# A change to a kernel

A Trainium2 kernel in raw Bass. Each change is traced through the code before it is run; then its result is given, and at the end why.

## The inputs

From the reference program:

~~~python
D_MODEL = 1024
BATCH = 1
SEQ = 512
DEPTH = 2
EPS = 1e-6
ROPE_THETA = 500000.0
Q_BLOCK = 128
D_FF = 2816
NEG_BIG = -1e30
FORCE_SCORE = 1e9
A_HEADS = 6
A_Q_RANK = 192
A_KV_RANK = 128
A_NOPE = 64
A_ROPE = 32
A_V = 64
B_HEADS = 6
B_KV_GROUPS = 2
B_HPG = B_HEADS // B_KV_GROUPS
B_DH = 64
B_ROT = B_DH // 4
CMP_LEN = 32
CMP_STRIDE = 16
SLC_LEN = 64
SLC_TOPN = 16
WINDOW = 512
C_HEADS = 4
C_DH = 32
C_ROT = C_DH // 4
MIX_WIDTH = A_HEADS * A_V + B_HEADS * B_DH + C_HEADS * 2 * C_DH
A_COLS = A_Q_RANK + A_KV_RANK + A_ROPE
B_COLS = B_HEADS * B_DH + 6 * B_KV_GROUPS * B_DH + 3 * B_HEADS
C_COLS = 3 * C_HEADS * 2 * C_DH
IN_COLS = A_COLS + B_COLS + C_COLS
DEPTH_2 = 1
D_MIX = D_MODEL
ATTN_HEAD_DIM = 64
ATTN_HEADS = (D_MIX // 2) // ATTN_HEAD_DIM
ATTN_WIDTH = ATTN_HEADS * ATTN_HEAD_DIM
DILATED_PATTERNS = ((128, 1), (512, 4), (2048, 16))
ALIBI_MAX_BIAS = 8.0
HGRN_KEY_DIM = 128
HGRN_VAL_DIM = 128
HGRN_HEADS = (D_MIX - ATTN_WIDTH) // HGRN_VAL_DIM
def setup_inputs(seed=0):
    out = dict(first_inputs(seed))
    for name, value in second_inputs(seed + 1).items():
        if name != "x":
            out[name + "_2"] = value
    return out
def setup_inputs(seed=0):
    import zlib
    import numpy as np
    out = dict(_drawn_inputs(seed))
    spreads = {}
    factors = {'ffn1_norm': 3.199,
     'mla_q_norm': 8.0,
     'mla_kv_norm': 5.676,
     'nsa_pe_k': 7.491,
     'diff_lk2': 2.71,
     'diff_sub_norm': 3.958,
     'ffn2_norm': 3.801,
     'norm1_w_2': 3.356,
     'attn_q_norm_w_2': 7.552,
     'attn_k_norm_w_2': 8.0,
     'hgrn_lb_fwd_2': 7.317,
     'hgrn_lb_bwd_2': 8.0,
     'hgrn_out_norm_w_2': 5.171,
     'norm2_w_2': 4.223}
    for name, (base, spread) in spreads.items():
        noise = np.random.default_rng([zlib.crc32(name.encode()), seed]).standard_normal(out[name].shape)
        drawn = base * np.exp(spread * noise) if base else spread * noise
        out[name] = jnp.asarray(drawn.astype(out[name].dtype))
    for name, factor in factors.items():
        out[name] = (out[name] * factor).astype(out[name].dtype)
    return out
~~~

## The kernel

This version passes the check below. Parts that the changes do not touch are left out, as marked.

~~~python
import math
import numpy as np
import concourse.bass as bass
from concourse import mybir
F32 = mybir.dt.float32
F32R = mybir.dt.float32r
BF16 = mybir.dt.bfloat16
I32 = mybir.dt.int32
ALU = mybir.AluOpType
ACT = mybir.ActivationFunctionType
AX = mybir.AxisListType
P = 128
D = 1024
T = 512
LAYERS = 2
KC = D // P
NT = T // P
D_FF = 2816
FFN_ITEMS = D_FF // P
EPS = 1e-6
THETA = 500000.0
NEG = -1e30
A_HEADS, A_QR, A_NOPE, A_ROPE = 6, 192, 64, 32
# ... lines 24 to 27 left out
CMP_LEN, CMP_STRIDE = 32, 16
N_CMP = (T - CMP_LEN) // CMP_STRIDE + 1
# ... lines 30 to 46 left out
MIX_ITEMS = 13
# ... lines 48 to 57 left out
COL_SUB = 96
# ... lines 59 to 63 left out
N_ROWS = ROW_OUT + H_DK + 32
C_ID, C_BLK, C_TRI = 0, 128, 256
# ... lines 66 to 81 left out
    for at, period, first, half in ((C_RA, P, 64, 16), (C_RB, 64, 0, 8), (C_RC, 32, 0, 4)):
# ... lines 83 to 87 left out
        last = np.arange(N_CMP) * CMP_STRIDE + CMP_LEN - 1
        c[:, C_CMP + i * N_CMP:C_CMP + (i + 1) * N_CMP] = np.where(last[None] <= (i * P + p)[:, None], 0, NEG)
    c[:, C_ROWM] = p >= CMP_LEN - 1
    for n, (period, first, rot) in enumerate(((P, 64, A_ROPE), (64, 0, B_ROT), (32, 0, C_ROT))):
# ... lines 92 to 97 left out
    mult = np.zeros(dist.shape)
# ... lines 99 to 109 left out
class Count:
    def __init__(self):
        self.at, self.own, self.reg, self.rate, self.mark = {}, {}, None, {}, {}
# ... lines 113 to 117 left out
    def next(self, sem, n=1, lag=0):
        self.at[sem.name] = self.at.get(sem.name, 0) + n
        return self.value(sem, self.at[sem.name] - lag)
    def skip(self, sem, n=1):
        self.at[sem.name] = self.at.get(sem.name, 0) + n
    def one(self, sem, n=1):
        self.own[sem.name] = self.own.get(sem.name, 0) + n
        return n
    def made(self, sem, lag=0):
        return self.value(sem, self.own.get(sem.name, 0) - lag)
# ... lines 128 to 137 left out
def program(nc, ffn_w, mix_w, second_w, moe_w, x_in, pos_in, cols_in, rows_in, const_in, const2_in, out):
# ... lines 139 to 154 left out
    rows = sb("rows", N_ROWS)
# ... lines 156 to 159 left out
    rms = sb("rms", T)
# ... lines 161 to 167 left out
    bank = [banks[:, b] for b in range(8)]
    def new(*names):
        made = [nc.alloc_semaphore(n) for n in names]
        return made if len(names) > 1 else made[0]
# ... lines 172 to 181 left out
    hid_ready, turned, gu_high = new("hid_ready", "turned", "gu_high")
    down_high_ready, x_high, x_split, cleared, rest_split, y_high, aff_copied = new("down_high_ready", "x_high", "x_split", "cleared", "rest_split", "y_high", "aff_copied")
    piece_high, piece_split = new("piece_high", "piece_split")
    prod_ready, taken_act, taken_dve = new("prod_ready", "taken_act", "taken_dve")
    rot_ready, cos_done, rope_done = new("rot_ready", "cos_done", "rope_done")
    fold_ready, fold_copied, fold_split = new("fold_ready", "fold_copied", "fold_split")
# ... lines 188 to 194 stand in the diff
    keys_ready, diag_mm, diag_put, head_mm, head_out = new("keys_ready", "diag_mm", "diag_put", "head_mm", "head_out")
    logit_ready, logit_max, logit_exp, aff_ready = new("logit_ready", "logit_max", "logit_exp", "aff_ready")
    affT_ready, slotT_ready, slot_ready = new("affT_ready", "slotT_ready", "slot_ready")
# ... lines 198 to 202 left out
    cst = lambda at, n=1, r=slice(0, P): const[r, at:at + n]
    ident = cst(C_ID, P)
    ident16, tri16 = mask16[:, 0:P], mask16[:, P:2 * P]
    cmp16 = lambda i: mask16[:, 2 * P + i * N_CMP:2 * P + (i + 1) * N_CMP]
    col = lambda at, r=slice(0, P): cols[r, at:at + 1]
# ... lines 208 to 210 left out
    QB, KB = chunks(9728, 3), chunks(11264, 4)
    VB = view(13312, NT * 256, a=NT)
    GATE = view(14336, NT * 18, a=NT)
    KCMP, VCMP, HID = view(14408, N_CMP), view(14440, 2 * 64, a=2), view(14568, 2 * N_CMP, a=2)
    QC, KCc = chunks(14640, 2), chunks(15664, 2)
    VC = view(16688, NT * 256, a=NT)
    assert 16688 + 1024 <= 18432
    LAM, CB = small[:, 0:4], small[:, 4:8]
# ... lines 219 to 222 left out
    MIXED_HI, MIXED_LO = h_lo, h_hi
# ... lines 224 to 232 left out
    TURN, VALUES = 3, 4
# ... lines 234 to 287 left out
        return dict(terms=terms, p0=p0, rows=rows_, n=n, dst=dst, scale=scale, need=need, free=free, add=add, piece=piece)
    FRESH_HI = rounded("fresh_hi", "mix", 14336, 4096).rearrange("p (b n) -> p b n", b=2)
    def piece(item, at, width, c0, n, jobs, fresh=2, turns=2):
        cut = lambda a: a[:, item % SLOTS, 0:KC * width].rearrange("p (k n) -> p k n", k=KC)[:, :, c0:c0 + n]
# ... lines 292 to 299 left out
    def feats(outs, v_hi=h_hi, v_lo=h_lo, add=False):
        return lambda hi, lo: [job([t for k in range(KC) for t in in_parts(hi[:, k, c:c + p0 + m], lo[:, k, c:c + p0 + m], v_hi[:, k, :], v_lo[:, k, :])],
                                   p0, m, T, dst, scale, add=add) for c, m, dst, p0, scale in outs]
# ... lines 303 to 311 left out
    def pieces(plan, width, item, at, fresh=2, turns=2):
# ... lines 313 to 333 left out
        r, at = [], 0
# ... lines 335 to 351 left out
    def project_out(b, hi=MIXED_HI, lo=MIXED_LO):
        r, at = [], 0
        for n, width in enumerate((384, 384, 256)):
            plan = [(c, min(256, width - c), feats([(P * j, P, x[:, 3 * n + c // P + j], 0, None) for j in range(min(2, (width - c) // P))],
                                                   hi, lo, add=True)) for c in range(0, width, 256)]
# ... lines 357 to 359 left out
    def project_second(b):
# ... lines 361 to 363 left out
        r, at = [], 0
        for n in range(11):
            if n < 6:
                plan = [(0, 256, toks(256, [tok[n][:, i] for i in range(NT)])), (256, 128, take(1))]
            else:
                plan = [(0, 256, take(2))] + ([(256, 128, take(1))] if n < 10 else [])
            r += pieces(plan, 384 if n < 10 else 256, b + n, at, turns=3)
# ... lines 371 to 407 stand in the diff
            for m in (2 * n, 2 * n + 1):
                s = slice(64 * (m % 2), 64 * (m % 2) + 64)
# ... lines 410 to 424 stand in the diff
        return [dict(src=[x[:, k] for k in range(KC)], dst=[h[:, k] for k in range(KC)], gain=[col(at + k) for k in range(KC)],
                     rows=[P] * KC, ones=ones, width=D)]
    def norm_final():
        return [dict(norm_x(COL_FINAL)[0], dst=[x[:, k] for k in range(KC)])]
    def norm_mla(l):
        a = COL_MLAQ + 2 * l
        return [dict(src=[CQ[:, 0], CQ[0:64, 1]], dst=[CQ[:, 0], CQ[0:64, 1]], gain=[col(a), col(a + 1, slice(0, 64))],
                     rows=[P, 64], ones=ones, width=A_QR),
# ... lines 433 to 462 left out
    per_layer = 2 * FFN_ITEMS + MIX_ITEMS
# ... lines 464 to 469 left out
    def release(sem_, n):
        counts[sem_.name] = counts.get(sem_.name, 0) + n
# ... lines 472 to 488 left out
    def _(sp):
# ... lines 490 to 497 left out
        def load_loop(n, src, trips):
            with sp.Fori(1, 1 + trips) as i:
                for r in range(SLOTS):
                    done, v = released[n + r]
                    each = released[n + r + 1][1] - v
                    sp.wait_ge(done, (i - 1) * (SLOTS * each) + v)
# ... lines 504 to 517 left out
        for r in range(SECOND_ITEMS):
            if r == 12:
                sp.wait_ge(attended, LAYERS + 1)
# ... lines 521 to 534 left out
        sp.wait_ge(down_used, LAYERS * 2 * FFN_ITEMS * KC + (N_EXPERTS // 2) * KC)
# ... lines 536 to 538 left out
    def _(pool):
# ... lines 540 to 549 left out
        def low_parts():
            for k in range(KC):
                pool.wait_ge(high_ready, c.next(high_ready))
                pool.tensor_tensor(h_lo[:, k], prob[:, k % 2], h_hi[:, k].bitcast(F32), ALU.subtract).then_inc(low_ready, 1)
        def gemm(jobs, parts):
            for n, q in enumerate([j["piece"] for j in jobs if j["piece"]]):
                if n == 1:
                    parts()
                pool.wait_ge(piece_high, c.next(piece_high))
                pool.tensor_tensor(q["lo"], q["raw"], q["hi"].bitcast(F32), ALU.subtract).then_inc(piece_split, 1)
        def transposed(raw, hi, lo):
# ... lines 561 to 569 stand in the diff
                    by = 2 * (a % 4) + e
                    pool.tensor_scalar(v, v, RDEN[:, by:by + 1], u["gate"][e][i] if u["gate"][e] else 1.0, ALU.mult, ALU.mult).then_inc(scaled_ready, 1)
        def mixed_parts():
            transposed(lambda q: h[:, q] if q < 4 else OT[:, q], lambda q: OT_HI[:, q], lambda q: OT_LO[:, q])
        def ffn(base, norm_stage=False):
            def up_low(n):
                w, s = ring[:, (base + n) % SLOTS, 0:2048], W_UP[:, n % 2]
                pool.wait_ge(w_high, c.next(w_high))
                pool.tensor_tensor(s[:, 1], w, s[:, 0].bitcast(F32), ALU.subtract).then_inc(up_split, 1)
            def down_low(n):
                w, s = ring[:, (base + n) % SLOTS, 2048:3072], W_DOWN[:, n % 2]
                pool.wait_ge(w_high, c.next(w_high))
                pool.tensor_tensor(s[:, 1], w, s[:, 0].bitcast(F32), ALU.subtract).then_inc(down_split, 1)
# ... lines 583 to 601 left out
        for l in range(LAYERS):
# ... lines 603 to 605 left out
            gemm(project_one(b + FFN_ITEMS), low_parts)
# ... lines 607 to 609 left out
            for m in range(A_HEADS):
                pool.tensor_copy(KA[64:96, m], KPE[64:96, 0])
# ... lines 612 to 618 stand in the diff
            ffn(b + FFN_ITEMS + MIX_ITEMS)
        pool.dma_start(table[:, 0:N_CONST2], const2_in).then_inc(second_in, 16)
        pool.wait_ge(second_in, 16)
# ... lines 622 to 628 stand in the diff
            for d in range(2):
                pool.wait_ge(scan_ready, c.next(scan_ready))
                pool.wait_ge(decay_ready, c.next(decay_ready, 0))
                pool.tensor_tensor(pair(DD[d][:, 0], NT), BC[d][:, :, P:P + 1].to_broadcast([P, NT, P]),
                                   cum(d), ALU.subtract).then_inc(diff_ready, 1)
        total_less_cum()
        for m in range(H_HEADS):
            pool.wait_ge(head_mm, c.next(head_mm, 1, lag=1))
            pool.memset(AT, 0.0).then_inc(keys_ready, 1)
            pool.tensor_tensor(KSUM, pair(K2[0][:, m], NT), pair(K2[1][:, m], NT), ALU.add).then_inc(keys_ready, 1)
            for n, w in enumerate(LEVELS):
                for d in range(2):
                    if n == 0:
                        pool.wait_ge(fac_ready, c.next(fac_ready))
                    pool.wait_ge(decay_ready, c.next(decay_ready, 1, lag=4))
                    v = cum(d).rearrange("p i (j w) -> p i j w", w=2 * w)
                    r = w if d else w - 1
                    pool.tensor_tensor(DD[d][:, n % 2].rearrange("p (i j w) -> p i j w", i=NT, w=2 * w), v,
                                       v[:, :, :, r:r + 1].to_broadcast([P, NT, 64 // w, 2 * w]), ALU.subtract).then_inc(diff_ready, 1)
# ... lines 648 to 661 left out
        def moe_step(n, last=False):
            if not last or n + 4 < 16:
# ... lines 664 to 667 left out
                pool.tensor_tensor(lo[:, 1024:POOL_COLS], w[:, 1024:POOL_COLS], hi[:, 1024:POOL_COLS], ALU.subtract).then_inc(up_split, 1)
# ... lines 669 to 679 left out
    def _(act):
# ... lines 681 to 684 left out
        def up_high(base, n):
            arrived(base + n)
            act.activation(W_UP[:, n % 2, 0], ring[:, (base + n) % SLOTS, 0:2048], ACT.Copy).then_inc(w_high, 1)
        def down_high(base, n):
            act.wait_ge(down_ready, c.next(down_ready, KC, lag=2 * KC))
            act.activation(W_DOWN[:, n % 2, 0], ring[:, (base + n) % SLOTS, 2048:3072], ACT.Copy).then_inc(w_high, 1)
        def norm(groups, split=False, after=None, splits=()):
            for g in groups:
# ... lines 693 to 701 left out
                act.activation(rms, rms, ACT.Sqrt).then_inc(rms_ready, 1)
            for k in range(KC if split else 0):
                act.wait_ge(normed, c.next(normed))
                act.activation(h_hi[:, k], prob[:, k % 2], ACT.Copy).then_inc(high_ready, 1)
# ... lines 706 to 709 left out
        def highs(jobs):
            todo = [j["piece"] for j in jobs if j["piece"]]
            def high():
                if todo:
# ... lines 714 to 717 left out
                    act.activation(q["hi"], q["raw"], ACT.Copy).then_inc(piece_high, 1)
# ... lines 719 to 733 left out
        def transposed(dst, high=None):
            for q in range(len(dst)):
# ... lines 736 to 739 left out
                act.activation(dst[q], src, ACT.Copy).then_inc(fold_copied, 1)
        def project_mixed(jobs):
            high = highs(jobs)
            high()
            for q in range(4):
                act.activation(OT_HI[:, q], h[:, q], ACT.Copy).then_inc(fold_copied, 1)
# ... lines 746 to 748 left out
        def ffn(base):
            def silu(n):
                act.wait_ge(gu_ready, c.next(gu_ready, lag=2))
# ... lines 752 to 764 left out
            for n in range(SLOTS * (FFN_TRIPS + 1), FFN_ITEMS):
                silu(n)
                if n + 2 < FFN_ITEMS:
# ... lines 768 to 779 stand in the diff
                        n, by = u["tiles"][e][i]["n"], 2 * (a % 4) + e
                        src = PROBS[:, a % 4, e, 0:n] if u["bias"] is not None else SCORES[a % 2][:, e, 0:n]
# ... lines 782 to 811 stand in the diff
        for n in range(3):
            for q in range(2):
# ... lines 814 to 816 left out
        for l in range(LAYERS):
# ... lines 818 to 832 left out
            act.activation(LAM[:, 0:2], LAM[:, 0:2], ACT.Exp).then_inc(for_dve, 1)
# ... lines 834 to 837 left out
            for part in range(2):
                for g in range(B_GROUPS):
                    s = slice(64 * g, 64 * g + 64)
                    act.wait_ge(cmp_bias, c.next(cmp_bias))
# ... lines 842 to 848 stand in the diff
            high()
            high()
# ... lines 851 to 853 left out
            c.skip(down_used, (FFN_ITEMS - 1) * KC)
        norm(norm_final(), after=down_used)
        jobs = project_second(base_second)
        high = highs(jobs)
        norm(norm_x(COL_N1), split=True, after=normed, splits=(high, high))
        gemm(jobs, high, ahead=True)
# ... lines 860 to 866 stand in the diff
        for d in range(2):
            act.activation(K2[d], Z[d], ACT.Sigmoid, scale=-1.0).then_inc(step_act, c.one(step_act))
# ... lines 869 to 886 left out
        for m in range(H_HEADS):
            for n, w in enumerate(LEVELS):
                for d in range(2):
# ... lines 890 to 892 left out
                    act.wait_ge(lvl_ready, c.next(lvl_ready, 1, lag=4))
# ... lines 894 to 896 left out
                if n == 0:
                    for d in range(2):
                        act.wait_ge(off_ready, c.next(off_ready))
                        act.activation(AO[d][:, 0:3].rearrange("p i n -> p (i n)"), bank[4 * d][:, 0:384], ACT.Copy)
                        act.activation(AO[d][:, 3:6].rearrange("p i n -> p (i n)"), bank[4 * d + 1][:, 0:384],
                                       ACT.Copy).then_inc(off_copied, 1)
# ... lines 903 to 905 left out
            act.activation(OH[:, :, P * m:P * m + P], bank[7].rearrange("p (i n) -> p i n", i=NT),
                           ACT.Copy).then_inc(head_out, 1)
# ... lines 908 to 911 left out
        norm(norm_x(COL_N2), after=taken_dve)
# ... lines 913 to 923 left out
        def tokens_high(e, slot):
            act.activation(XP[e][:, 0], XIN[:, :, slot], ACT.Copy).then_inc(x_high, 1)
        def moe_gate_high(n):
            act.wait_ge(moe_in[n % MOE_SLOTS], c.next(moe_in[n % MOE_SLOTS], 16))
            act.activation(MOE_UP_HI[:, n % 2, 0:1024], MOE_SLOT[n % MOE_SLOTS][:, 0:1024], ACT.Copy).then_inc(w_high, 1)
        def moe_up_high(n):
            act.activation(MOE_UP_HI[:, n % 2, 1024:2048], MOE_SLOT[n % MOE_SLOTS][:, 1024:2048], ACT.Copy).then_inc(w_high, 1)
# ... lines 931 to 935 left out
        def moe_step(n, i, first=False, last=False):
# ... lines 937 to 974 left out
    def _(pe):
        c = Count()
        mm = nc.tensor.matmul
# ... lines 978 to 991 left out
        def gemm(jobs, split=True, parts=None):
            for n, j in enumerate(jobs):
# ... lines 994 to 999 left out
                if split:
                    taken = (taken_act, taken_dve)[n % 2]
                    pe.wait_ge(taken, c.next(taken, 1, lag=2))
                else:
                    pe.wait_ge(taken_dve, c.next(taken_dve, 1, lag=4))
# ... lines 1005 to 1010 left out
        def transposed(src, of=range(KC)):
            c.skip(fold_copied, KC - len(of))
            for q in of:
                pe.wait_ge(fold_copied, c.next(fold_copied, 1, lag=2))
# ... lines 1015 to 1017 left out
        def ropes(list_):
            for n, (X, R, cos, sin) in enumerate(list_):
                pe.wait_ge(rope_done, c.next(rope_done, 1, lag=4))
                p0, r = X.start_partition(), X.shape[0]
                mm(bank[n % 4][p0:p0 + r, :], R, X, start=True, stop=True).then_inc(rot_ready, 1)
        def ffn(base):
# ... lines 1024 to 1036 left out
            def down(n):
# ... lines 1038 to 1040 left out
                for q in range(KC):
                    pe.wait_ge(down_used, c.next(down_used, 1, lag=4))
                    mm(bank[4 + q % 4], w[:, 0, P * q:P * q + P], g[:, 1], start=True, stop=False)
                    mm(bank[4 + q % 4], w[:, 0, P * q:P * q + P], g[:, 0], start=False, stop=False)
                    mm(bank[4 + q % 4], w[:, 1, P * q:P * q + P], g[:, 0], start=False, stop=True).then_inc(down_ready, 1)
# ... lines 1046 to 1053 left out
                    down(r)
                c.looped(FFN_TRIPS)
            for n in range(SLOTS * (FFN_TRIPS + 1), FFN_ITEMS):
# ... lines 1057 to 1068 stand in the diff
                    pe.wait_ge(probs_ready, max(exps + 2 * (a - 1), 0))
                sides = [t[i] for t in u["tiles"]]
                n, o = sides[0]["n"], SCORES[a % 2]
                wide = 256 if sides[0]["q"].shape[0] <= 64 else T
                for c0 in range(0, n, wide):
                    for e, t in enumerate(sides):
                        c1 = min(c0 + wide, n)
                        last = mm(o[:, e, c0:c1], t["q"], t["k"][:, c0:c1], start=c0 == 0, stop=True, skip_group_check=True)
                for e, t in enumerate(sides):
                    if t["mask"] is not None:
                        m, at = t["mask"]
                        last = mm(o[:, e, at:at + m.shape[1]], ident16, m, start=False, stop=True, skip_group_check=True)
# ... lines 1081 to 1087 stand in the diff
                        last = nc.tensor.transpose(bank[2 + e][0:t["rows"], P * j:P * j + P],
# ... lines 1089 to 1119 stand in the diff
            ffn(b)
            b += FFN_ITEMS
            norm(norm_x(COL_MIX + 8 * l), into=bank[0])
# ... lines 1123 to 1145 left out
            for g in range(B_GROUPS):
                s = slice(64 * g, 64 * g + 64)
                mm(bank[4][s, 64:64 + N_CMP], w[0][s, 2048:2112], HID[s, 0], start=True, stop=True)
# ... lines 1149 to 1155 stand in the diff
            norm(norm_x(COL_FFN2 + 8 * l))
            ffn(b + MIX_ITEMS)
        norm(norm_final(), into=bank[0])
        norm(norm_x(COL_N1))
        gemm(project_second(base_second), parts=low_ready)
        meet(pe, c, "pe")
# ... lines 1162 to 1168 stand in the diff
        for m in range(H_HEADS):
            for d in range(2):
                pe.wait_ge(qk_ready, c.next(qk_ready))
                pe.wait_ge(off_copied, c.next(off_copied, 0))
                pe.wait_ge(lvl_put, c.next(lvl_put, 0))
                for n, (I, J) in enumerate(PAIRS[d]):
# ... lines 1175 to 1177 left out
            for n, w in enumerate(LEVELS):
                for d in range(2):
# ... lines 1180 to 1182 left out
                    pe.wait_ge(lvl_put, c.next(lvl_put, 1, lag=4))
# ... lines 1184 to 1193 left out
            pe.wait_ge(head_out, c.next(head_out, 1, lag=1))
# ... lines 1195 to 1240 left out
        def moe_step(n, i, first=False, last=False):
            j = n + 2
            if not last or j < 16:
# ... lines 1244 to 1251 left out
                for k in range(KC):
                    mm(o, xs[:, 1, k], hi[:, k], start=k == 0, stop=False)
                    mm(o, xs[:, 0, k], hi[:, k], start=False, stop=False)
                    done = mm(o, xs[:, 0, k], lo[:, k], start=False, stop=k == KC - 1)
# ... lines 1256 to 1263 left out
            if n >= 0:
# ... lines 1265 to 1268 left out
                for s in range(2):
# ... lines 1270 to 1272 left out
                    done = mm(bank[3 + s], g[:, 0], lo[:, w], start=False, stop=n == 15)
# ... lines 1274 to 1286 left out
    def _(dve):
        c = Count()
        V = nc.vector
# ... lines 1290 to 1312 left out
        def norm(groups, split=False, sums=bank[7]):
            for g in groups:
                dve.wait_ge(sq_used, c.next(sq_used, len(g["src"])))
                dve.wait_ge(normed, c.made(normed))
                V.tensor_scalar(rms, sums, 1.0 / g["width"], EPS, ALU.mult, ALU.add).then_inc(ms_ready, 1)
                dve.wait_ge(rms_ready, c.next(rms_ready))
                step(V.reciprocal(rms, rms))
                for k, (s, o, gain, r) in enumerate(zip(g["src"], g["dst"], g["gain"], g["rows"])):
                    if split:
                        o = prob[:, k % 2]
                        dve.wait_ge(low_ready, c.next(low_ready, lag=2))
                    V.scalar_tensor_tensor(o, s, gain, rms[0:r, :], ALU.mult, ALU.mult).then_inc(normed, c.one(normed))
# ... lines 1325 to 1338 left out
        def ropes(list_):
            for n, (X, R, cos, sin) in enumerate(list_):
# ... lines 1341 to 1345 left out
                V.tensor_tensor(X, X, t, ALU.add).then_inc(rope_done, c.one(rope_done))
        def hidden_parts(n):
# ... lines 1348 to 1351 left out
            V.tensor_tensor(g[:, 1], GU[:, n % 2], g[:, 0].bitcast(F32), ALU.subtract).then_inc(gu_ready, c.one(gu_ready))
        def add_down(scale):
            for q in range(KC):
                dve.wait_ge(down_ready, c.next(down_ready))
                dve.wait_ge(down_used, c.made(down_used, lag=KC - 1))
                V.scalar_tensor_tensor(x[:, q], bank[4 + q % 4], scale, x[:, q], ALU.mult, ALU.add).then_inc(down_used, c.one(down_used))
        def ffn():
# ... lines 1359 to 1366 left out
                for r in range(SLOTS):
                    both(r)
                c.looped(FFN_TRIPS)
# ... lines 1370 to 1380 stand in the diff
                    if i == 0:
                        for e in range(2):
                            step(V.scalar_tensor_tensor(HB[:, e], table[:, C2_DIST:C2_DIST + 896], -(2.0 ** -(u["bias"] + e + 1)),
                                                        table[:, C2_MULT:C2_MULT + 896], ALU.mult, ALU.add))
                    at = 384 - P * i
                    dve.wait_ge(pT_ready, max(turns + 2 * (a - 3), 0))
# ... lines 1387 to 1389 left out
                    step(V.scalar_tensor_tensor(src[:, 1], SCORES[a % 2][:, 1], E_DH ** -0.5, HB[:, 1, at:at + T], ALU.mult, ALU.add))
                else:
                    dve.wait_ge(scores_ready, c.next(scores_ready))
                V.tensor_reduce(NM[:, 2 * (a % 2):2 * (a % 2) + 2], src, AX.X, ALU.max, negate=True).then_inc(max_ready, 1)
            def reciprocal(a):
                dve.wait_ge(probs_ready, c.next(probs_ready, 2))
# ... lines 1396 to 1444 stand in the diff
            step(V.tensor_tensor(sqv.rearrange("p (i m n) -> p i m n", i=NT, m=heads), v, v, ALU.mult))
            step(V.tensor_reduce(MS16, sqv.rearrange("p (a n) -> p a n", n=n), AX.X, ALU.add))
            V.tensor_scalar(MS16, MS16, 1.0 / n, EPS, ALU.mult, ALU.add).then_inc(for_act, 1)
# ... lines 1448 to 1457 left out
        for l in range(LAYERS):
            lam_init = 0.8 - 0.6 * math.exp(-0.3 * l)
# ... lines 1460 to 1468 left out
            V.tensor_reduce(LAM[:, 0:2], lp.rearrange("p (a n) -> p a n", a=2), AX.X, ALU.add).then_inc(for_act, 1)
# ... lines 1470 to 1484 left out
                    V.tensor_copy(CB[s, part:part + 1], bank[4 + 2 * part + g][s, 32:33]).then_inc(cmp_bias, 1)
            dve.wait_ge(cmp_ready, c.next(cmp_ready))
            V.tensor_copy(KCMP, bank[4][:, 64:64 + N_CMP])
# ... lines 1488 to 1494 stand in the diff
            ffn()
        norm(norm_final(), sums=bank[0])
        norm(norm_x(COL_N1), split=True)
        gemm(project_second(0))
# ... lines 1499 to 1505 stand in the diff
        step(V.tensor_scalar(LBT, LBT, 1.0, None, ALU.add))
        step(V.reciprocal(LB, LBT))
        step(V.tensor_scalar(OMLB, LB, -1.0, 1.0, ALU.mult, ALU.add))
# ... lines 1509 to 1524 left out
        for m in range(H_HEADS):
# ... lines 1526 to 1538 left out
            def product(n, d):
# ... lines 1540 to 1542 left out
                left, right = (q, k[d]) if d else (k[d], q)
                V.tensor_tensor(o[0], halves(left, w)[0], e[0], ALU.mult)
                V.tensor_tensor(o[1], halves(right, w)[1], e[1], ALU.mult).then_inc(lvl_ready, 1)
            def put(n, d):
# ... lines 1547 to 1549 left out
                mask = table[:, at:at + 64].bitcast(I32).rearrange("p (j w) -> p j w", w=w)
# ... lines 1551 to 1629 left out
        def moe_step(n, i, first=False, last=False):
# ... lines 1631 to 1670 left out
def kernel(**inputs):
# ... lines 1672 to 1709 left out
        mixes.append(items([tiled(v) for v in parts] + [mla] + phi + by_columns(wo)))
# ... lines 1711 to 1726 left out
    for l in range(LAYERS):
        cols[:, COL_SUB + l] = np.tile(a["diff_sub_norm"][l], 2)
# ... lines 1729 to 1751 left out
~~~

## The check

Each version is built for the chip and then run in the instruction-level simulator with its race detector on. The run must end, and the outputs must be finite and agree with the reference within bounds. A version can fail by a data race, a semaphore race, a deadlock, NaN or inf, wrong values, a read of memory that it has not written, or a refusal by the build. The simulator fills memory that was never written with NaN and refuses most reads of bytes that still belong to an earlier tile.

## Change 1, to the kernel above

~~~diff
--- before.py
+++ after.py
@@ -188,7 +188,8 @@
     cmp_ready, cmp_bias, cmp_hid = new("cmp_ready", "cmp_bias", "cmp_hid")
     scores_ready, max_ready, probs_ready = new("scores_ready", "max_ready", "probs_ready")
     den_ready, scaled_ready, pT_ready, pT_copied = new("den_ready", "scaled_ready", "pT_ready", "pT_copied")
-    pv_ready, o_high, o_done, attended = new("pv_ready", "o_high", "o_done", "attended")
+    pv_ready, o_high, attended = new("pv_ready", "o_high", "attended")
+    o_done = new("o_done0", "o_done1")
     o_raw, o_squared, o_sums, o_mean, o_root, o_normed = new("o_raw", "o_squared", "o_sums", "o_mean", "o_root", "o_normed")
     scan_ready, fac_ready, qk_ready, off_ready, off_copied = new("scan_ready", "fac_ready", "qk_ready", "off_ready", "off_copied")
     diff_ready, decay_ready, lvl_ready, lvl_mm, lvl_put = new("diff_ready", "decay_ready", "lvl_ready", "lvl_mm", "lvl_put")
@@ -371,37 +372,46 @@
             at += len(plan)
         return r
     def two(sides, to, first=True, last=True, gate=(None, None), bias=None):
-        return dict(tiles=[t for t, _ in sides], vs=[v for _, v in sides], to=to, first=first, last=last, gate=gate, bias=bias, at=0)
-    def in_order(pairs):
+        return dict(tiles=[t for t, _ in sides], vs=[v for _, v in sides], to=to, first=first, last=last, gate=gate, bias=bias)
+    def one_by_one(pairs):
         at = -1
         for u in pairs:
             at += u["first"]
-            u["at"] = at
-        return pairs
+            u["bank"], u["turn"] = at % 2, at // 2
+        return [(u, i) for u in pairs for i in range(NT)]
+    def side_by_side(left, right, turns):
+        for n, stream in enumerate((left, right)):
+            turn = -1
+            for u in stream:
+                turn += u["first"]
+                u["bank"], u["turn"] = n, turn
+        streams = [iter([(u, i) for u in stream for i in range(NT)]) for stream in (left, right)]
+        return [next(streams[s]) for taken in turns for n in range(max(taken)) for s in range(2) if n < taken[s]]
     def causal(q, k, v):
         return [dict(q=q[:, i * P:(i + 1) * P], k=k[:, 0:(i + 1) * P], n=(i + 1) * P, mask=(tri16, i * P),
                      blocks=i + 1, rows=P) for i in range(NT)], [v(j) for j in range(NT)]
-    def mixer_pairs():
-        r = []
+    def mixer_steps():
+        r, side, rest = [], [], []
         for n in range(C_HEADS // 2):
             for comp in range(2):
                 sides = []
                 for m in (2 * n, 2 * n + 1):
                     s = slice(64 * (m % 2) + 32 * comp, 64 * (m % 2) + 32 * comp + 32)
                     sides.append(causal(QC[s, n], KCc[s, n], lambda j, m=m: VC[:, j, 64 * m:64 * m + 64]))
-                r.append(two(sides, 6 + n, comp == 0, comp == 1, ([LAM[:, 3:4]] * NT,) * 2 if comp else (None, None)))
+                side.append(two(sides, 6 + n, comp == 0, comp == 1, ([LAM[:, 3:4]] * NT,) * 2 if comp else (None, None)))
         for j in range(B_HPG):
             gates = lambda w: [[GATE[:, i, 3 * (g * B_HPG + j) + w:3 * (g * B_HPG + j) + w + 1] for i in range(NT)] for g in range(B_GROUPS)]
             half = [slice(64 * g, 64 * g + 64) for g in range(B_GROUPS)]
-            r.append(two([([dict(q=QB[s, j, i * P:(i + 1) * P], k=KCMP[s, :], n=N_CMP, mask=(cmp16(i), 0), blocks=1, rows=N_CMP)
+            rest.append(two([([dict(q=QB[s, j, i * P:(i + 1) * P], k=KCMP[s, :], n=N_CMP, mask=(cmp16(i), 0), blocks=1, rows=N_CMP)
                             for i in range(NT)], [VCMP[0:N_CMP, g, :]]) for g, s in enumerate(half)], 3 + j, True, False, gates(0)))
             for w in (1, 2):
-                r.append(two([causal(QB[s, j], KB[s, 1 + w], lambda t, g=g, w=w: VB[:, t, 128 * (w - 1) + 64 * g:128 * (w - 1) + 64 * g + 64])
+                rest.append(two([causal(QB[s, j], KB[s, 1 + w], lambda t, g=g, w=w: VB[:, t, 128 * (w - 1) + 64 * g:128 * (w - 1) + 64 * g + 64])
                               for g, s in enumerate(half)], 3 + j, False, w == 2, gates(w)))
         for n in range(A_HEADS // 2):
             r.append(two([causal(QA[0:96, m], KA[0:96, m], lambda j, m=m: VA[:, j, 64 * m:64 * m + 64]) for m in (2 * n, 2 * n + 1)], n))
-        return in_order(r)
-    def dilated_pairs():
+        left, right = r[1:] + rest[0:6] + r[0:1], side + rest[6:9]
+        return side_by_side(left, right, [(8, 8), (8, 0), (8, 8), (12, 0), (0, 12)])
+    def dilated_steps():
         r = []
         for n in range(E_HEADS // 2):
             sides = []
@@ -410,15 +420,17 @@
                 sides.append(([dict(q=QD[s, n, i * P:(i + 1) * P], k=KD[s, n], n=T, mask=None, blocks=NT, rows=P) for i in range(NT)],
                               [VD[:, j, 64 * m:64 * m + 64] for j in range(NT)]))
             r.append(two(sides, n, bias=2 * n))
-        return in_order(r)
+        return one_by_one(r)
     def turned_keys(slot):
         return ring[:, slot % SLOTS, :].rearrange("p (b e n) -> p b e n", b=3, e=2)
-    def pairs_done(pairs, a, lag):
+    def pairs_done(steps, a, lag):
         n = a - lag - VALUES
-        done = n >= 0 and n % NT == NT - 1 and n // NT < len(pairs)
-        return pairs[n // NT] if done and pairs[n // NT]["last"] else None
-    def normed_pairs(pairs, a, lag):
-        u = pairs_done(pairs, a, lag)
+        if n < 0 or n >= len(steps):
+            return None
+        u, i = steps[n]
+        return u if u["last"] and i == NT - 1 else None
+    def normed_pairs(steps, a, lag):
+        u = pairs_done(steps, a, lag)
         return u if u is not None and u["to"] >= 6 else None
     HB = view(16384, 2 * 896, a=2)
     def norm_x(at):
@@ -561,9 +573,8 @@
             for q in range(KC):
                 pool.wait_ge(fold_copied, c.next(fold_copied))
                 pool.tensor_tensor(lo(q), raw(q), hi(q).bitcast(F32), ALU.subtract).then_inc(fold_split, 1)
-        def attention(pairs):
-            for a in range(NT * len(pairs)):
-                u, i = pairs[a // NT], a % NT
+        def attention(steps):
+            for a, (u, i) in enumerate(steps):
                 pool.wait_ge(den_ready, c.next(den_ready))
                 for e in range(2):
                     v = PROBS[:, a % 4, e, 0:u["tiles"][e][i]["n"]]
@@ -612,7 +623,7 @@
             meet(pool, c, "pool")
             ropes(ropes_mla())
             meet(pool, c, "pool")
-            attention(mixer_pairs())
+            attention(mixer_steps())
             meet(pool, c, "pool")
             gemm(project_out(b + FFN_ITEMS + 10), lambda: None)
             ffn(b + FFN_ITEMS + MIX_ITEMS, norm_stage=True)
@@ -622,7 +633,7 @@
         gemm(project_second(base_second), low_parts)
         meet(pool, c, "pool")
         meet(pool, c, "pool")
-        attention(dilated_pairs())
+        attention(dilated_steps())
         for stage in ("attention", "gates"):
             meet(pool, c, "pool")
         def total_less_cum():
@@ -768,12 +779,11 @@
                     up_high(base, n + 2)
                 if n + 1 < FFN_ITEMS:
                     down_high(base, n + 1)
-        def attention(pairs, PT):
-            steps = NT * len(pairs)
+        def attention(steps, PT):
             turns, sums = c.at.get(pT_ready.name, 0), c.at.get(pv_ready.name, 0)
-            for a in range(steps + VALUES + 9):
-                if a < steps:
-                    u, i = pairs[a // NT], a % NT
+            for a in range(len(steps) + VALUES + 9):
+                if a < len(steps):
+                    u, i = steps[a]
                     act.wait_ge(max_ready, c.next(max_ready))
                     act.wait_ge(pT_ready, max(turns + 2 * (a - 3), 0))
                     for e in range(2):
@@ -782,30 +792,30 @@
                         act.activation(PROBS[:, a % 4, e, 0:n], src, ACT.Exp, bias=NM[:, 2 * (a % 2) + e:2 * (a % 2) + e + 1],
                                        accum_out=DEN[:, by:by + 1]).then_inc(probs_ready, 1)
                 t = a - TURN
-                if 0 <= t < steps and pairs[t // NT]["bias"] is not None:
+                if 0 <= t < len(steps) and steps[t][0]["bias"] is not None:
                     act.wait_ge(pT_ready, turns + 2 * t + 2)
                     act.wait_ge(pv_ready, max(sums + t - 2, 0))
                     act.activation(PT[:, t % 3], banks[:, 2:4], ACT.Copy).then_inc(pT_copied, 1)
-                u = pairs_done(pairs, a, 1)
+                u = pairs_done(steps, a, 1)
                 if u:
-                    act.wait_ge(pv_ready, sums + NT * (pairs.index(u) + 1))
-                    o = bank[4 + u["at"] % 2]
+                    act.wait_ge(pv_ready, sums + a - VALUES)
+                    o = bank[4 + u["bank"]]
                     if u["bias"] is not None:
-                        act.activation(h[:, u["to"]], o, ACT.Copy).then_inc(o_done, 1)
+                        act.activation(h[:, u["to"]], o, ACT.Copy).then_inc(o_done[u["bank"]], 1)
                     elif u["to"] >= 6:
                         act.wait_ge(o_raw, c.next(o_raw))
                         act.activation(QC[:, u["to"] - 6], KCc[:, u["to"] - 6], ACT.Square).then_inc(o_squared, 1)
                     else:
                         act.activation(MIXED_HI[:, u["to"]], o, ACT.Copy).then_inc(o_high, 1)
-                if normed_pairs(pairs, a, 5):
+                if normed_pairs(steps, a, 5):
                     act.wait_ge(o_mean, c.next(o_mean))
                     act.activation(rms, rms, ACT.Sqrt).then_inc(o_root, 1)
-                u = normed_pairs(pairs, a, 7)
+                u = normed_pairs(steps, a, 7)
                 if u:
                     act.wait_ge(o_normed, c.next(o_normed))
                     act.activation(MIXED_HI[:, u["to"]], KCc[:, u["to"] - 6], ACT.Copy).then_inc(o_high, 1)
-            c.skip(pT_ready, 2 * steps)
-            c.skip(pv_ready, steps)
+            c.skip(pT_ready, 2 * len(steps))
+            c.skip(pv_ready, len(steps))
         def root(v):
             act.wait_ge(for_act, c.next(for_act))
             act.activation(v, v, ACT.Sqrt).then_inc(for_dve, 1)
@@ -842,7 +852,7 @@
                     act.activation(HID[s, part], bank[4 + 2 * part + g][s, 0:N_CMP], ACT.Silu,
                                    bias=CB[s, part:part + 1]).then_inc(cmp_hid, 1)
             meet(act, c, "act")
-            attention(mixer_pairs(), turned_keys(b + 13))
+            attention(mixer_steps(), turned_keys(b + 13))
             meet(act, c, "act")
             jobs = project_out(b + 10)
             high = highs(jobs)
@@ -860,7 +870,7 @@
         meet(act, c, "act")
         norm(norm_heads())
         meet(act, c, "act")
-        attention(dilated_pairs(), turned_keys(2))
+        attention(dilated_steps(), turned_keys(2))
         meet(act, c, "act")
         act.wait_ge(for_act, c.next(for_act))
         act.activation(LBT, LBT, ACT.Exp).then_inc(for_dve, 1)
@@ -1057,12 +1067,11 @@
                 if n + 1 < FFN_ITEMS:
                     up(n + 1)
                 down(n)
-        def attention(pairs, PT):
-            steps = NT * len(pairs)
-            exps, maxima, freed = (c.at.get(v.name, 0) for v in (probs_ready, max_ready, o_done))
+        def attention(steps, PT):
+            exps, maxima, *freed = (c.at.get(v.name, 0) for v in (probs_ready, max_ready, *o_done))
             copies = c.at.get(pT_copied.name, 0)
             def scores(a):
-                u, i = pairs[a // NT], a % NT
+                u, i = steps[a]
                 if u["bias"] is not None:
                     pe.wait_ge(max_ready, max(maxima + a - 1, 0))
                 else:
@@ -1081,7 +1090,7 @@
                 last.then_inc(scores_ready, 1)
             def turn(a):
                 for e in range(2):
-                    t = pairs[a // NT]["tiles"][e][a % NT]
+                    t = steps[a][0]["tiles"][e][steps[a][1]]
                     pe.wait_ge(pT_copied, copies + a)
                     pe.wait_ge(scaled_ready, c.next(scaled_ready))
                     for j in range(t["blocks"]):
@@ -1089,31 +1098,32 @@
                                                    PROBS[:, a % 4, e, P * j:P * j + t["rows"]], ident)
                     last.then_inc(pT_ready, 1)
             def values(a):
-                u, i = pairs[a // NT], a % NT
-                t, o = u["tiles"][0][i], bank[4 + u["at"] % 2]
+                u, i = steps[a]
+                t, o = u["tiles"][0][i], bank[4 + u["bank"]]
                 pe.wait_ge(pT_copied, copies + a + 1)
                 if u["first"] and i == 0:
-                    pe.wait_ge(o_done, max(freed + u["at"] - 1, 0))
+                    pe.wait_ge(o_done[u["bank"]], freed[u["bank"]] + u["turn"])
                 for j in range(t["blocks"]):
                     for e in range(2):
                         last = mm(o[64 * e:64 * e + 64, P * i:P * i + P], u["vs"][e][j], PT[0:t["rows"], a % 3, e, P * j:P * j + P],
                                   start=u["first"] and i == 0 and j == 0, stop=True, skip_group_check=True)
                 last.then_inc(pv_ready, 1)
-            for a in range(steps + VALUES + 9):
-                if a < steps:
+            for a in range(len(steps) + VALUES + 9):
+                if a < len(steps):
                     scores(a)
-                if 0 <= a - TURN < steps:
+                if 0 <= a - TURN < len(steps):
                     turn(a - TURN)
-                if 0 <= a - VALUES < steps:
+                if 0 <= a - VALUES < len(steps):
                     values(a - VALUES)
-                u = normed_pairs(pairs, a, 3)
+                u = normed_pairs(steps, a, 3)
                 if u:
                     pe.wait_ge(o_squared, c.next(o_squared))
-                    mm(bank[4 + u["at"] % 2], cst(C_BLK, P), QC[:, u["to"] - 6], start=True, stop=True).then_inc(o_sums, 1)
-            c.skip(probs_ready, 2 * steps)
-            c.skip(max_ready, steps)
-            c.skip(pT_copied, steps)
-            c.skip(o_done, 1 + pairs[-1]["at"])
+                    mm(bank[4 + u["bank"]], cst(C_BLK, P), QC[:, u["to"] - 6], start=True, stop=True).then_inc(o_sums, 1)
+            c.skip(probs_ready, 2 * len(steps))
+            c.skip(max_ready, len(steps))
+            c.skip(pT_copied, len(steps))
+            for n in range(2):
+                c.skip(o_done[n], sum(u["last"] and i == 0 and u["bank"] == n for u, i in steps))
         for l in range(LAYERS):
             b = l * per_layer
             norm(norm_x(COL_FFN1 + 8 * l), into=bank[0])
@@ -1149,7 +1159,7 @@
                 last = mm(bank[5 + g][0:N_CMP, 64:128], HID[s, 1], w[1][s, 2048:2112], start=True, stop=True)
             last.then_inc(cmp_ready, 1)
             meet(pe, c, "pe")
-            attention(mixer_pairs(), turned_keys(b + 13))
+            attention(mixer_steps(), turned_keys(b + 13))
             pe.drain().then_inc(attended, 1)
             meet(pe, c, "pe")
             gemm(project_out(b + 10), split=False)
@@ -1162,7 +1172,7 @@
         norm(norm_heads())
         keep_warm(8)
         meet(pe, c, "pe")
-        attention(dilated_pairs(), turned_keys(2))
+        attention(dilated_steps(), turned_keys(2))
         pe.drain().then_inc(attended, 1)
         meet(pe, c, "pe")
         meet(pe, c, "pe")
@@ -1370,11 +1380,10 @@
             for n in range(SLOTS * (FFN_TRIPS + 1), FFN_ITEMS - 1):
                 both(n)
             add_down(0.5)
-        def attention(pairs, PT, factor=1.0, gain=None):
-            steps = NT * len(pairs)
+        def attention(steps, PT, factor=1.0, gain=None):
             sums, turns = c.at.get(pv_ready.name, 0), c.at.get(pT_ready.name, 0)
             def maximum(a):
-                u, i = pairs[a // NT], a % NT
+                u, i = steps[a]
                 n = u["tiles"][0][i]["n"]
                 src = SCORES[a % 2][:, :, 0:n]
                 if u["bias"] is not None:
@@ -1396,49 +1405,48 @@
                 both = slice(2 * (a % 4), 2 * (a % 4) + 2)
                 V.reciprocal(RDEN[:, both], DEN[:, both]).then_inc(den_ready, 1)
             def copied(a):
-                t = pairs[a // NT]["tiles"][0][a % NT]
-                if pairs[a // NT]["bias"] is not None:
+                t = steps[a][0]["tiles"][0][steps[a][1]]
+                if steps[a][0]["bias"] is not None:
                     return
                 dve.wait_ge(pT_ready, turns + 2 * a + 2)
                 dve.wait_ge(pv_ready, max(sums + a - 2, 0))
                 V.tensor_copy(PT[0:t["rows"], a % 3, :, 0:P * t["blocks"]], banks[0:t["rows"], 2:4, 0:P * t["blocks"]]).then_inc(pT_copied, 1)
-            def result(u):
-                o = bank[4 + u["at"] % 2]
+            def result(u, a):
+                o = bank[4 + u["bank"]]
                 if u["bias"] is not None:
                     return
                 if u["to"] >= 6:
-                    dve.wait_ge(pv_ready, sums + NT * (pairs.index(u) + 1))
+                    dve.wait_ge(pv_ready, sums + a - VALUES)
                     V.tensor_copy(KCc[:, u["to"] - 6], o).then_inc(o_raw, 1)
                 else:
                     dve.wait_ge(o_high, c.next(o_high))
-                    V.tensor_tensor(MIXED_LO[:, u["to"]], o, MIXED_HI[:, u["to"]].bitcast(F32), ALU.subtract).then_inc(o_done, 1)
-            for a in range(steps + VALUES + 9):
-                if a < steps:
+                    V.tensor_tensor(MIXED_LO[:, u["to"]], o, MIXED_HI[:, u["to"]].bitcast(F32), ALU.subtract).then_inc(o_done[u["bank"]], 1)
+            for a in range(len(steps) + VALUES + 9):
+                if a < len(steps):
                     maximum(a)
-                if 0 <= a - 1 < steps:
+                if 0 <= a - 1 < len(steps):
                     reciprocal(a - 1)
-                if 0 <= a - TURN < steps:
+                if 0 <= a - TURN < len(steps):
                     copied(a - TURN)
-                u = pairs_done(pairs, a, 1)
+                u = pairs_done(steps, a, 1)
                 if u:
-                    result(u)
-                u = normed_pairs(pairs, a, 4)
+                    result(u, a)
+                u = normed_pairs(steps, a, 4)
                 if u:
                     dve.wait_ge(o_sums, c.next(o_sums))
-                    V.tensor_scalar(rms, bank[4 + u["at"] % 2], 1.0 / (64 * factor ** 2), EPS / factor ** 2, ALU.mult, ALU.add).then_inc(o_mean, 1)
-                    c.skip(o_done)
-                u = normed_pairs(pairs, a, 6)
+                    V.tensor_scalar(rms, bank[4 + u["bank"]], 1.0 / (64 * factor ** 2), EPS / factor ** 2, ALU.mult, ALU.add).then_inc(o_mean, 1)
+                u = normed_pairs(steps, a, 6)
                 if u:
                     dve.wait_ge(o_root, c.next(o_root))
                     step(V.reciprocal(rms, rms))
                     raw = KCc[:, u["to"] - 6]
                     V.scalar_tensor_tensor(raw, raw, gain, rms, ALU.mult, ALU.mult).then_inc(o_normed, 1)
-                u = normed_pairs(pairs, a, 8)
+                u = normed_pairs(steps, a, 8)
                 if u:
                     dve.wait_ge(o_high, c.next(o_high))
-                    V.tensor_tensor(MIXED_LO[:, u["to"]], KCc[:, u["to"] - 6], MIXED_HI[:, u["to"]].bitcast(F32), ALU.subtract).then_inc(o_done, 1)
-            c.skip(pT_ready, 2 * steps)
-            c.skip(pv_ready, steps)
+                    V.tensor_tensor(MIXED_LO[:, u["to"]], KCc[:, u["to"] - 6], MIXED_HI[:, u["to"]].bitcast(F32), ALU.subtract).then_inc(o_done[u["bank"]], 1)
+            c.skip(pT_ready, 2 * len(steps))
+            c.skip(pv_ready, len(steps))
         def head_norm(col0, heads, n, gain, factor, gate=None):
             v = OH[:, :, col0:col0 + heads * n].rearrange("p i (m n) -> p i m n", m=heads)
             sqv = SUBSQ[:, 0:NT * heads * n]
@@ -1488,7 +1496,7 @@
             for g in range(B_GROUPS):
                 V.tensor_copy(VCMP[0:N_CMP, g], bank[5 + g][0:N_CMP, 64:128])
             meet(dve, c, "dve")
-            attention(mixer_pairs(), turned_keys(l * per_layer + FFN_ITEMS + 13), 1.0 - lam_init, col(COL_SUB + l))
+            attention(mixer_steps(), turned_keys(l * per_layer + FFN_ITEMS + 13), 1.0 - lam_init, col(COL_SUB + l))
             meet(dve, c, "dve")
             gemm(project_out(0), split=False)
             norm(norm_x(COL_FFN2 + 8 * l), split=True)
@@ -1499,7 +1507,7 @@
         meet(dve, c, "dve")
         norm(norm_heads())
         meet(dve, c, "dve")
-        attention(dilated_pairs(), turned_keys(2))
+        attention(dilated_steps(), turned_keys(2))
         meet(dve, c, "dve")
         V.tensor_tensor(LBT, cols[:, COL_LB + 8:COL_LB + 16], cols[:, COL_LB:COL_LB + 8], ALU.subtract).then_inc(for_act, 1)
         dve.wait_ge(for_dve, c.next(for_dve))
~~~

### Trace

**Step 1. The hunks, in order.**
- Semaphores: `o_done` becomes a list of two, `o_done0` and `o_done1`.
- Plans: `in_order` gives way to `one_by_one` and `side_by_side`. A plan is now a list of `(u, i)`, and each unit carries `bank` and `turn`. The mixer is split into a left and a right stream.
- `pairs_done` and, through it, `normed_pairs` index steps instead of `n // NT`.
- Pool attention: iteration only.
- Act attention: `pv_ready` target is `sums + a - VALUES`; output bank is `4 + u["bank"]`.
- PE attention: the wait on `o_done[bank]` is `freed[bank] + turn`; two skips at the end.
- DVE attention: `result(u, a)`, per-bank increments, `c.skip(o_done)` removed.
- Call sites: `mixer_steps`, `dilated_steps`.

**Step 2. Do the turns consume both streams exactly?**
Left is `r[1:] + rest[0:6] + r[0:1]`: 2 + 6 + 1 = 9 units, 36 steps. Right is `side + rest[6:9]`: 4 + 3 = 7 units, 28 steps. The turns sum to 8+8+8+12 = 36 and 8+0+8+0+12 = 28. No `next` runs dry and no step is lost. Total is 64.

Step numbers:
- 0..15 alternate: left is A1 (0,2,4,6) and A2 (8..14); right is C0 comp 0 (1..7) and comp 1 (9..15).
- 16..23 are left: rest0, rest1.
- 24..39 alternate: rest2 ends at 30, rest3 at 38; C1 comp 0 ends at 31, comp 1 at 39.
- 40..51 are left: rest4, rest5 (ends 47), A0 (48..51).
- 52..63 are right: rest6..rest8.

**Step 3. Do the per-bank counts match?**
Turns in bank 4: A1 0, A2 1, rest0 2, rest3 3, A0 4. Releases in bank 4: A1, A2, rest2, rest5, A0, five in all. Bank 5 turns: C0 0, C1 1, rest6 2; releases C0, C1, rest8, three. Each `first` waits `freed + turn`, which is the number of earlier releases of that bank. The skip `sum(u["last"] and i == 0 and u["bank"] == n ...)` gives 5 and 3, so layer 1 starts at 5/3 and the dilated pass at 10/6. DVE never waits on `o_done` in the printed lines, so its removed skip takes no wait away.

**Step 4. Is the completion target right?**
At lag 1, `n = a - 1 - VALUES`, so n+1 = a-4 = `a - VALUES`. For A1, n = 6, a = 11, target 7: `values(0..6)` have finished. For rest8, n = 63, a = 68, target 64. The loop runs to a = 76, and the longest lag needed past 63 is covered.

**Step 5. Can the shared `o_high` be paired with the wrong unit?**
Act increments it at lag 1 for plain units and lag 7 for normed ones; DVE waits at lag 1 and lag 8. A plain unit finishing at the same trip as DVE's lag 8 would swap them.
C0: n = 15, Act at a = 26, DVE at a = 27. A plain unit done at a = 27 would need n = 22, inside rest1, which is not `last`.
C1: n = 39, Act at a = 50, DVE at a = 51. The next plain one, rest5, has n = 47, a = 52.
Act's order is 11, 19, 26, 35, 50, 52, 56, 68; DVE's is 11, 19, 27, 35, 51, 52, 56, 68. Units agree one by one.

**Step 6. Is a bank rewritten while it is in use by the norm chain?**
C0 in bank 5: raw copy a = 20, sums matmul a = 22, mean read a = 23, release a = 27. The next bank 5 value is step 25 at PE trip 29, behind `o_done1 >= freed + 1`. Meanwhile trips 20..28 write bank 4 only. C1: release a = 51, next bank 5 value is step 52 at trip 56, behind turn 2. PE never touches the bank DVE or Act is reading; the bank × quadrant collision of the Trainium skill's PSUM page is thus avoided.

**Step 7. Do interleaved accumulation groups disturb one another?**
`start=u["first"] and i == 0 and j == 0` fires once per side, on 64-partition halves. The skill's PSUM page limits the clear to the 2 KiB bank and the quadrants written. Left groups are only in bank 4 and right groups only in bank 5, and units within a stream are sequential. C comp 1 adds onto comp 0 with nothing else in bank 5 between.

**Step 8. Is there a cyclic wait where consecutive units share a bank?**
Tightest is A0 after rest5. PE at a = 52 runs `scores(52)`, `turn(49)`, then `values(48)` waiting for turn 4. The release is DVE's `result` at a = 52. Before it DVE needs scores 52 (issued already), probabilities of 51 (Act trip 51), `turn(49)` (already issued) and `pv_ready` 47 (trip 50). It then needs `o_high` from Act at a = 52, which needs max 52, `turn(48)` and `pv_ready` 48, made by `values(47)` at PE trip 51. `turn(49)` needs copy 48 (DVE trip 51) and Pool's scaling of 49. Every dependency points to an earlier issue, so the wait is met.
Other boundaries: A2's value starts at trip 12 against release 11; rest0 20 against 19; rest3 36 against 35. All are looser.

**Step 9. Do overwritten operands still have readers?**
`KCc[:, 0]` is overwritten at a = 20 after `pv_ready` 16, and `QC[:, 0]` after `o_raw`. All C0 scores are steps up to 15, issued on PE before `values(15)`; matmuls complete in program order by the skill's TensorE page. C1 reads chunk 1. `rms` serves C0 in trips 23..27 and C1 in 47..51, disjoint. MIXED slices 1 and 2 are now written early; the declarations of QA, KA and VA are left out, but the printed arena chunks do not name `h_lo` or `h_hi`.

**Step 10. Do the rotating buffers survive mixed shapes?**
`PROBS` a%4, `PT` a%3, `SCORES` a%2 and `NM` a%2 follow the global step, with unchanged waits: Act awaits `turns + 2*(a-3)`, which covers `turn(a-4)`. Each step's transposes write `rows` × `blocks` for both sides, and the copy reads exactly that region, so a 31-row step beside a 128-row one exposes nothing unwritten.

**Step 11. The dilated pass.**
`one_by_one` gives bank `at % 2` and turn `at // 2`. Unit 2 waits for base + 1 in bank 4, made by Act's copy at a = 8; the value is at trip 12. Act increments here and DVE in the mixer, but meets separate the phases. Steps go to DVE and Act in the same form; `result` returns for bias units.

**Step 12. Syntax and limits.**
`new(...)` with two names returns a list, and `exps, maxima, *freed` unpacks four values. One semaphore is added; the full total cannot be formed from the printed lines. No instruction gets a new kind of operand.

**Step 13. Weighing.**
No fault was found. The riskiest new access is `values(48)` writing bank 4 straight after rest5, closed by `pe.wait_ge(o_done[u["bank"]], freed[u["bank"]] + u["turn"])`. Next is the `o_high` pairing, which holds because of the chosen turns. The forecast is a pass; the remaining risk lies in the omitted lines.

Verdict before the run: it passes the check (chance of passing: 90 in 100).

### Result

The version passed the check. It also gave the right result on a Trainium2 chip.

## Why change 1 passed

A near version deadlocked:

~~~text
DeadlockException: Deadlock detected!
simulate(): machine quiescent with 39 timeline(s) still parked — deadlock:
  core 0 I-178: parked on SemWait { wait: SyncWait { sync_type: semaphore, id: 173, ant_name: Some("attended"), wait_mode: sem_ge_imm, wait_value: Some(1), wait_reg: None }, receive_overhead_ns: 0 }
  core 0 I-19427: parked on SemWait { wait: SyncWait { sync_type: semaphore, id: 164, ant_name: Some("scores_ready"), wait_mode: sem_ge_imm, wait_value: Some(23), wait_reg: None }, receive_overhead_ns: 7 }
[cut]
~~~

From that version to this one:

~~~diff
--- before.py
+++ after.py
@@ -380,5 +380,5 @@
             u["bank"], u["turn"] = at % 2, at // 2
         return [(u, i) for u in pairs for i in range(NT)]
-    def side_by_side(left, right):
+    def side_by_side(left, right, turns):
         for n, stream in enumerate((left, right)):
             turn = -1
@@ -386,6 +386,6 @@
                 turn += u["first"]
                 u["bank"], u["turn"] = n, turn
-        steps = [[(u, i) for u in stream for i in range(NT)] for stream in (left, right)]
-        return [st for two_ in zip(*steps) for st in two_]
+        streams = [iter([(u, i) for u in stream for i in range(NT)]) for stream in (left, right)]
+        return [next(streams[s]) for taken in turns for n in range(max(taken)) for s in range(2) if n < taken[s]]
     def causal(q, k, v):
         return [dict(q=q[:, i * P:(i + 1) * P], k=k[:, 0:(i + 1) * P], n=(i + 1) * P, mask=(tri16, i * P),
@@ -410,5 +410,6 @@
         for n in range(A_HEADS // 2):
             r.append(two([causal(QA[0:96, m], KA[0:96, m], lambda j, m=m: VA[:, j, 64 * m:64 * m + 64]) for m in (2 * n, 2 * n + 1)], n))
-        return side_by_side(r[1:] + rest[0:3] + rest[3:6], side[0:2] + r[0:1] + side[2:4] + rest[6:9])
+        left, right = r[1:] + rest[0:6] + r[0:1], side + rest[6:9]
+        return side_by_side(left, right, [(8, 8), (8, 0), (8, 8), (12, 0), (0, 12)])
     def dilated_steps():
         r = []
~~~

The place most easily broken is bank 5 after a normed pair. Its bank is released only at lag 8: the first C pair ends at step 15, so DVE increments `o_done[1]` at trip 15 + 4 + 8 = 27. PE waits for that in `values` of the next right unit, through `freed[u["bank"]] + u["turn"]`.

The list `[(8, 8), (8, 0), (8, 8), (12, 0), (0, 12)]` keeps it right. Steps 16 to 23 are all left, so the next right unit starts at step 25, and its values come at trip 29. The second C pair ends at 39 and releases at 51; the next right value is step 52 at trip 56.

The near version alternated strictly, with `r[0:1]` directly after `side[0:2]`. That unit's first step was 17, so PE stood in trip 21 waiting for a release due at DVE trip 27. It never issued `scores(22)`. The message shows `scores_ready` awaited at 23, exactly the count of `scores(22)`; that I-19427 is DVE's `maximum(22)` is likely. The `attended` wait follows from it.

The deciding rule comes from the code: a wait in PE's stream must need nothing that depends on PE's later instructions.

The trace in hindsight. The forecast was right. Step 6 decided it, with release 27 against value trip 29 and 51 against 56; step 8 closed the same-trip wait at 52.

Step 6 is false in "trips 20..28 write bank 4 only": the sums matmul writes bank 5 at trip 22; only `values` keeps to bank 4. Step 9 is false in "`rms` serves C0 in trips 23..27 and C1 in 47..51": `rms` is used in 23 to 25 and 47 to 49.

Step 9's view of MIXED and step 12's semaphore total rested on left-out lines; the pass settles both for this build. Step 13 named `values(48)` riskiest, while the near run failed on the bank 5 reuse after the first C pair.

To carry over. When software-pipelined units are reordered over fixed PSUM banks, compute for each bank the trip of its late release and the trip of the next unit's first write, and check that nothing before that release needs a PE instruction issued after the wait.
